# A change to a kernel

A Trainium2 kernel in Tile. Each change is traced through the code before it is run; then its result is given, and at the end why.

## The inputs

From the reference program:

~~~python
D_MODEL = 1024
BATCH = 1
SEQ = 128
DEPTH = 1
DEC_BATCH = 1
DEC_SEQ = 512
PAST_LEN = 128
GRID_W = 64
FFT_GROUPS = 4
FFT_GC = 128
FFT_W = FFT_GROUPS * FFT_GC
SGU_GROUPS = 4
SGU_GC = 128
SGU_W = SGU_GROUPS * SGU_GC
SGU_CHUNK = 128
GLA_H = 4
GLA_DK = 128
GLA_DV = 256
GLA_LR = 16
GLA_GATE_NORM = 16.0
GLA_CHUNK = 64
D_FF = 2816
N_BRANCH = 3
N_ADA = 6
LN_EPS = 1e-5
SPLITS = [FFT_W, SGU_W, SGU_W, GLA_H * GLA_DK, GLA_H * GLA_DK, GLA_H * GLA_DV, GLA_H * GLA_DV, 2 * GLA_LR, N_BRANCH * D_MODEL]
D_IN = sum(SPLITS)
kernel_name = "hybrid_fourier_sgu_gla_diffusion_step"
_first_inputs = setup_inputs
_narrow_inputs = setup_inputs
~~~

The reference program's inputs, by name, type and shape:

~~~text
x_prompt: float32 [1, 128, 1024]
x_sample: float32 [1, 512, 1024]
state_gla: float32 [1, 1, 2, 4, 128, 256]
c: float32 [1, 1024]
c_ctx: float32 [1024]
w_in: float32 [1, 1024, 7712]
b_merge: float32 [1, 3, 1024]
w_fft_out: float32 [1, 512, 1024]
sgu_g: float32 [1, 512]
sgu_ws: float32 [1, 4, 128, 128]
sgu_b: float32 [1, 4, 128]
w_sgu_out: float32 [1, 512, 1024]
gla_w2: float32 [1, 2, 16, 512]
gla_b: float32 [1, 2, 512]
gla_norm_g: float32 [1, 256]
w_gla_out: float32 [1, 1024, 1024]
w_o: float32 [1, 1024, 1024]
ln1_g: float32 [1, 1024]
ln1_b: float32 [1, 1024]
w_ada: float32 [1, 1024, 6144]
b_ada: float32 [1, 6144]
w_up: float32 [1, 1024, 5632]
w_dw: float32 [1, 3, 3, 2816]
b_dw: float32 [1, 2816]
w_down: float32 [1, 2816, 1024]
ln2_g: float32 [1, 1024]
ln2_b: float32 [1, 1024]
~~~

## The kernel

This version passes the check below. Parts that the changes do not touch are left out, as marked.

~~~python
import math
from contextlib import ExitStack
import numpy as np
import concourse.bass as bass
import concourse.tile as tile
from concourse import mybir
from concourse._compat import with_exitstack
F32 = mybir.dt.float32
F32R = mybir.dt.float32r
I32 = mybir.dt.int32
U32 = mybir.dt.uint32
AF = mybir.ActivationFunctionType
ALU = mybir.AluOpType
PSUM = bass.MemoryType.PSUM
P = 128
D = 1024
KT = D // P
TP = 128
TS = 512
T = TP + TS
NT = T // P
H = 4
DK = 128
DV = 256
LR = 16
CH = 64
DFF = 2816
NF = DFF // P
PARTS = [range(0, 6), range(6, 14), range(14, 22)]
N_CHUNKS = 152
VL = DV + 2 * LR
LAG = 11
AHEAD = 2
N3 = 1, 1, 0
U21 = 3
WARM = 36
HOOK = 2, 7
FFT_FILL = 8, 2
MANUAL3 = {mybir.EngineType.PE, mybir.EngineType.DVE, mybir.EngineType.Activation}
GRID_W = 64
GRID_H = TS // GRID_W
NFQ = 258
EPS = 1e-5
ALPHA = 2.0 ** 0.25
MAGIC = float(0x5F3759DF - 0x400000 - 0x40000000)
HALVES = ((0, 320), (320, 320))
TILES = ((0, 384), (384, 256))
C_A, C_U, C_SV, C_Q, C_K, C_V, C_R, C_LR, C_GM = 0, 512, 1024, 1536, 2048, 2560, 3584, 4608, 4640
PB_ADA, PB_MERGE, PB_GLAB, PB_GNORM, PB_SGUG, PB_BDW, PB_WDW = 0, 32, 56, 64, 66, 70, 92
N_PAR = PB_WDW + 9 * NF
CI_ID, CI_MF, CI_MB, CI_S2 = 0, 128, 256, 384
CI_SB = CI_S2 + 2 * KT
N_CST = CI_SB + 256
def pack_weights(w, plan):
    out = np.zeros((N_CHUNKS, P, 1024), np.float32)
    for n, s in enumerate(plan):
        if s[0] == "vl":
            for i, k in enumerate(range(3 * s[1], min(3 * s[1] + 3, KT))):
                rows = slice(k * P, (k + 1) * P)
                out[n, :, i * VL:i * VL + DV] = w["w_in"][rows, C_V:C_V + DV]
                out[n, :, i * VL + DV:(i + 1) * VL] = w["w_in"][rows, C_LR:C_LR + 2 * LR]
        elif s[0] == "w2":
            for r in range(3):
                for d in range(2):
                    out[n, r * 32 + d * LR:r * 32 + (d + 1) * LR, d * 512:(d + 1) * 512] = w["gla_w2"][d]
        elif s[0] == "cm":
# ... lines 67 to 87 left out
        for nh in range(2):
# ... lines 89 to 92 left out
def pack_params(w):
    def cols(v):
        v = v.reshape(-1)
        return v.reshape(v.size // P, P).T
    ba = w["b_ada"].reshape(6, D)
    gb = w["gla_b"].reshape(2, H, DK)
    return np.concatenate(
        [cols(ba[1]), cols(ba[0]), cols(ba[4]), cols(ba[3]), cols(w["b_merge"]), cols(gb),
         cols(w["gla_norm_g"]), cols(w["sgu_g"]), cols(w["b_dw"]), cols(w["w_dw"])],
        axis=1,
    )
def const_tables():
# ... lines 105 to 107 left out
    same = (m // CH) == (l // CH)
# ... lines 109 to 117 left out
    cs = np.concatenate([np.cos(a), np.sin(a)], axis=1)
    pr = np.concatenate([np.cos(a), -np.sin(a)], axis=1) / math.sqrt(TP * P)
    t = np.arange(TS)
    f = np.arange(NFQ)
# ... lines 122 to 125 left out
    f32 = np.float32
    return c, np.concatenate([cs, pr], axis=1).astype(f32), tk.astype(f32)
@with_exitstack
def layer_kernel(ctx, tc, wst, wada, par, cst, ftab, ttab, cond, x, state, sgub, wst_t, rows, bg, y, snew):
    nc = tc.nc
    V, A, PE = nc.vector, nc.scalar, nc.tensor
    plan = {}
    names = {"n": 0}
    def nm(s):
        names["n"] += 1
        return f"{s}_{names['n']}"
    cp = ctx.enter_context(tc.tile_pool(name="cp", bufs=1))
    strm = ctx.enter_context(tc.tile_pool(name="strm", bufs=2))
    hp = ctx.enter_context(tc.tile_pool(name="hp", bufs=16))
    gop = ctx.enter_context(tc.tile_pool(name="gop", bufs=16))
    mp = ctx.enter_context(tc.tile_pool(name="mp", bufs=8))
    pps = ctx.enter_context(tc.tile_pool(name="pps", bufs=2, space=PSUM))
    p1s = ctx.enter_context(tc.tile_pool(name="p1s", bufs=4, space=PSUM))
    def ppt(s="pp"):
        return pps.tile([P, 2, 512], F32, tag="pp", name=nm(s))
    def p1t(s="p1"):
        return p1s.tile([P, 512], F32, tag="p1", name=nm(s))
    def ht():
        return hp.tile([P, T], F32R, tag="h", name=nm("h"))
    def got(dt=F32R):
        return gop.tile([P, T], dt, tag="go", name=nm("go"))
    def mt():
        return mp.tile([P, T], F32, tag="m", name=nm("m"))
    def pv(pp):
        return pp[:, :, 0:320]
    def tv(t):
        return t.rearrange("p (a b) -> p a b", a=2)
    def low(out, src, hi):
        V.tensor_tensor(out, src, hi.bitcast(F32), op=ALU.subtract)
    def raw_chunk(src):
        r = strm.tile([P, 1024], F32, tag="raw", name=nm("raw"))
        nc.sync.dma_start(out=r, in_=src)
        return r
    def ada_chunk(pool, i):
        r = pool.tile([P, 4 * NFQ], F32, tag="rawa", bufs=2, name=nm("rawa"))
        nc.sync.dma_start(out=r[:, 0:1024], in_=wada[i])
        return r
    def raw_weights(*spec):
        i = plan.setdefault(spec, len(plan))
        return raw_chunk(wst[i])
    def chunk(*spec):
        return split(raw_weights(*spec))
    def split(r):
        wh = strm.tile([P, 1024], F32R, tag="wh", bufs=4, name=nm("wh"))
        wl = strm.tile([P, 1024], F32R, tag="wl", bufs=4, name=nm("wl"))
        A.copy(wh, r)
        low(wl, r, wh)
        return wh, wl
    def mm3(out, l, r, start, stop):
        PE.matmul(out, lhsT=l[0], rhs=r[0], start=start, stop=False)
        PE.matmul(out, lhsT=l[0], rhs=r[1], start=False, stop=False)
        PE.matmul(out, lhsT=l[1], rhs=r[0], start=False, stop=stop)
    def sl(pair, s):
        return pair[0][:, s], pair[1][:, s]
    def proj_cm(pp, w, acts, off=0):
        for _ in proj_steps(pp, w, acts, off):
            pass
    def proj_steps(pp, w, acts, off=0):
        n = len(acts)
        for o, (g0, gn) in zip((pp[:, 0], pp[:, 1]), HALVES):
            for k in range(n):
                mm3(o[:, 0:gn], sl(w, slice(off + k * P, off + (k + 1) * P)),
                    sl(acts[k], slice(g0, g0 + gn)), k == 0, k == n - 1)
                yield
    def proj_step(banks, w, acts, k):
        for o, (g0, gn) in zip(banks, HALVES):
            mm3(o[:, 0:gn], sl(w, slice(k * P, (k + 1) * P)), sl(acts[k], slice(g0, g0 + gn)),
                k == 0, k == KT - 1)
    def newton_steps(pool, var, n, pre, scale=1.0):
        hv = pool.tile([P, n], F32, tag=pre + "hv", name=nm(pre + "hv"))
        yy = pool.tile([P, n], F32, tag=pre + "y", name=nm(pre + "y"))
        tt = pool.tile([P, n], F32, tag=pre + "t", name=nm(pre + "t"))
# ... lines 203 to 218 left out
    def newton(pool, var, n, pre, scale=1.0):
        yy, steps = newton_steps(pool, var, n, pre, scale)
        for _ in steps:
            pass
        return yy
    def weave(*streams):
        streams = [iter(s_) for s_ in streams]
        while streams:
            for s_ in list(streams):
                try:
                    f = next(s_)
                except StopIteration:
                    streams.remove(s_)
                    continue
                if f is not None:
                    f()
    def stats(pool, src, pre):
        n = src.shape[1] // 512
        st = pool.tile([P, n, 6], F32, tag=pre + "st", name=nm(pre + "st"))
        mv = pool.tile([P, 2], F32, tag=pre + "mv", name=nm(pre + "mv"))
        for i in range(n):
            V.bn_stats(st[:, i, :], src[:, i * 512:(i + 1) * 512])
        V.bn_aggr(mv, st.rearrange("p a b -> p (a b)"))
        return mv[:, 0:1], newton(pool, mv[:, 1:2], 1, pre)
    def bc(ap, n):
        return ap.to_broadcast(list(ap.shape[:-1]) + [n])
    cs_t = cp.tile([P, CI_SB], F32, name="cst")
    par_t = cp.tile([P, N_PAR], F32, name="par")
# ... lines 247 to 249 left out
    half = cp.tile([P, 26], F32, name="half")
    mod = cp.tile([P, 2, KT, 4], F32, name="mod")
    sel16 = cs_t[:, CI_S2:CI_S2 + 2 * KT]
    csil_w = cp.tile([P, KT, 46], F32, name="csil")
    csil = csil_w[:, :, 14:46]
    Tz = [cp.tile([P, P], F32, name=f"tz{i}") for i in range(2)]
    Uz = [cp.tile([P, P], F32, name=f"uz{i}") for i in range(2)]
    def pcol(base, i):
        return par_t[:, base + i:base + i + 1]
    def ada_cm(pool, which, js, raws, pa):
        n = len(js)
        def step(j):
            e, r_ = js.index(j), raws(j)
            for i in range(2):
                for g in range(4):
                    r = 2 * g + i
                    PE.matmul(pa[32 * g:32 * g + 32, 0:256], lhsT=csil_w[:, r, 14 - 2 * e:46 - 2 * e],
                              rhs=r_[r // 4][:, (r % 4) * 256:(r % 4 + 1) * 256],
                              start=(e == 0 and i == 0), stop=(e == n - 1 and i == 1))
            if e == n - 1:
                part = pool.tile([P, 256], F32, tag="adap", bufs=1, name=nm("adap"))
                A.copy(part, pa[:, 0:256])
                return part
        def spread(part):
            pb = [pa[:, 256 + 16 * i:256 + 16 * i + 2 * n] for i in range(2)]
            for i in range(2):
                PE.matmul(pb[i], lhsT=part[:, i * P:(i + 1) * P], rhs=sel16[:, 0:2 * n], start=True, stop=True)
            for i in range(2):
                b0 = PB_ADA + 16 * which + 8 * i + js[0]
                o = mod[:, which, js[0]:js[0] + n, 2 * i:2 * i + 2]
                V.tensor_tensor(o, pb[i].rearrange("p (j c) -> p j c", c=2),
                                par_t[:, b0:b0 + n].rearrange("p (j c) -> p j c", c=1).to_broadcast([P, n, 2]),
                                op=ALU.add)
                if i == 0:
                    V.tensor_scalar(o, o, 1.0, None, op0=ALU.add)
        return step, spread
    def ada_row(pool, out, which, n0):
        pas, parts = {}, {}
        def products(nh, c, r):
            for i in range(2):
                for g in range(4):
                    PE.matmul(pas[nh][32 * g:32 * g + 32, c], lhsT=csil[:, 2 * g + i, :], rhs=r[g][i],
                              start=(i == 0), stop=(i == 1))
        def half(nh):
            pas[nh] = p1t("adar")
            products(nh, slice(0, 512), [ada_pair(n0 + nh * 4 + g) for g in range(4)])
        def quarter(nh, q, pool):
            if q == 0:
                pas[nh] = p1t("adar")
            c = slice(q * 256, (q + 1) * 256)
            r = pool.tile([P, 4, 2, 256], F32, tag="rawq", name=nm("rawq"))
            src = wada[n0 + nh * 4:n0 + nh * 4 + 4].rearrange("g p (i c) -> p g i c", i=2)
            for g in range(4):
                nc.sync.dma_start(out=r[:, g], in_=src[:, g, :, c])
            products(nh, c, [[r[:, g, i] for i in range(2)] for g in range(4)])
        def take(nh):
            parts[nh] = pool.tile([P, 512], F32, tag="adar", bufs=2, name=nm("adar"))
            if nh:
                V.tensor_copy(parts[nh], pas[nh])
            else:
                A.copy(parts[nh], pas[nh])
        def finish(nh):
            part = parts[nh]
            brow = pool.tile([2, 512], F32, tag="brow", bufs=1, name=nm("brow"))
            nc.sync.dma_start(out=brow, in_=bg[which, nh * 512:(nh + 1) * 512].partition_broadcast(2))
            hi = pool.tile([P, 512], F32R, tag="adah", bufs=1, name=nm("adah"))
            lo = pool.tile([P, 512], F32R, tag="adal", bufs=1, name=nm("adal"))
            V.tensor_tensor(part[0:2, :], part[0:2, :], brow, op=ALU.add)
            A.copy(hi, part)
            low(lo, part, hi)
            for cd in range(2):
                pb = p1t("adab")
                PE.matmul(pb, lhsT=selb[:, cd * P:(cd + 1) * P], rhs=hi, start=True, stop=False)
                PE.matmul(pb, lhsT=selb[:, cd * P:(cd + 1) * P], rhs=lo, start=False, stop=True)
                A.copy(out[:, cd, nh * 512:(nh + 1) * 512], pb)
        return half, quarter, take, finish
    def ada_pair(i):
        pair = [mt()[:, 0:512] for _ in range(2)]
        for e, r in enumerate(pair):
            nc.sync.dma_start(out=r, in_=wada[i, :, e * 512:(e + 1) * 512])
        return pair
    def norm_stats(pool, a, sums, junk, pre):
        nmu = pool.tile([P, 1], F32, tag=pre + "nmu", name=nm(pre + "nmu"))
        ssq = pool.tile([P, 1], F32, tag=pre + "ssq", name=nm(pre + "ssq"))
        if len(sums) == 2:
            V.tensor_scalar(nmu, sums[0], sums[1], -1.0 / D, op0=ALU.add, op1=ALU.mult)
        else:
            V.tensor_scalar(nmu, sums[0], -1.0 / D, None, op0=ALU.mult)
        A.activation(junk, a, AF.Square, bias=nmu, accum_out=ssq)
        return nmu, newton(pool, ssq, 1, pre, 1.0 / D)
    def modulate(hi, tmp, src, which, k, cd, eng):
        sc = mod[:, which, k, cd:cd + 1]
        sh = mod[:, which, k, 2 + cd:3 + cd]
        A.activation(hi, src, AF.Identity, bias=sh, scale=sc)
        if eng is A:
            A.activation(tmp, src, AF.Identity, bias=sh, scale=sc)
        else:
            V.tensor_scalar(tmp, src, sc, sh, op0=ALU.mult, op1=ALU.add)
    A.preload_act_table_set("natural_log_exp_and_others")
    first = {}
    with tc.tile_pool(name="p0", bufs=1, reuse_waits="tile") as p0:
        xa = p0.tile([P, NT, D], F32, name="xa")
        cc = p0.tile([P, KT, 2], F32, name="cc")
        ce = p0.tile([P, KT, 2], F32, name="ce")
        zero = p0.tile([P, P], mybir.dt.bfloat16, name="zero")
        raws = {}
        def load_ada(k):
            for i in range(2):
                r = p0.tile([P, 1024], F32, tag="wa", bufs=6, name=nm("wa"))
                nc.sync.dma_start(out=r, in_=wada[2 * k + i])
                raws[k, i] = r
        def load_first(name, spec):
            r = raw_weights(*spec)
            wh = strm.tile([P, 1024], F32R, tag="wh", bufs=4, name=nm("wh"))
            wl = strm.tile([P, 1024], F32R, tag="wl", bufs=4, name=nm("wl"))
            first[name] = wh, wl
            fill[name] = r
# ... lines 367 to 388 left out
        def col(tag, n=1):
            return p0.tile([P, n], F32, name=nm(tag))
        def fill_h(name):
            A.copy(first[name][0], fill[name])
        def fill_l(name):
            low(first[name][1], fill[name], first[name][0])
        def turn_x(t):
            pp = ppt("xT")
            flat = pp.rearrange("p a b -> p (a b)")
            for k in range(KT):
                PE.transpose(flat[:, k * P:(k + 1) * P], xa[:, t, k * P:(k + 1) * P], ident)
            return flat
        def turn_halves(t):
            out = [p1t("xT"), p1t("xT")]
            for k in range(KT):
                PE.transpose(out[k // 4][:, (k % 4) * P:(k % 4 + 1) * P], xa[:, t, k * P:(k + 1) * P], ident)
            return out
        def warm(o, n):
            for _ in range(n):
                PE.matmul(o[:, 0:P], lhsT=zero, rhs=zero, start=True, stop=True)
        def make_h(k):
            tmp = p0.tile([P, T], F32, tag="htmp", bufs=2, name=nm("htmp"))
            hi, lo = ht(), ht()
            c = slice(k * P, (k + 1) * P)
            modulate(hi[:, 0:TP], tmp[:, 0:TP], xa[:, 0, c], 0, k, 0, V)
            v4 = lambda a: a[:, TP:].rearrange("p (t n) -> p t n", n=P)
            modulate(v4(hi), v4(tmp), xa[:, 1:NT, c], 0, k, 1, V)
            low(lo, tmp, hi)
            h.append((hi, lo))
        def bn(t):
            st = p0.tile([P, 2, 6], F32, name=nm("st"))
            mv = col("mv", 2)
            ops = [lambda i=i: V.bn_stats(st[:, i, :], xa[:, t, i * 512:(i + 1) * 512]) for i in range(2)]
            return mv, ops + [lambda: V.bn_aggr(mv, st.rearrange("p a b -> p (a b)"))]
        def sums(t):
            s_ = col("sum")
            junk = p0.tile([P, D], mybir.dt.bfloat16, tag="junk", bufs=1, name=nm("junk"))
            A.activation(junk, xa[:, t, :], AF.Identity, accum_out=s_)
            return s_, col("nmu"), col("var")
        def squares(t, s_, nmu, var):
            V.tensor_scalar(nmu, s_, -1.0 / (32 * D), None, op0=ALU.mult)
            junk = p0.tile([P, D], mybir.dt.bfloat16, tag="junk", bufs=1, name=nm("junk"))
            A.activation(junk, xa[:, t, :], AF.Square, bias=nmu, scale=1.0 / 32, accum_out=var)
        def apply_v(t, mu, rs):
            V.tensor_scalar(xa[:, t, :], xa[:, t, :], mu, rs, op0=ALU.subtract, op1=ALU.mult)
        def apply_a(t, nmu, rs):
            V.tensor_scalar(nmu, nmu, 32.0, rs, op0=ALU.mult, op1=ALU.mult)
            A.activation(xa[:, t, :], xa[:, t, :], AF.Identity, bias=nmu, scale=rs)
        def ada_two(k, pa):
            return ada_cm(p0, 0, range(k, k + 2), lambda j: [raws[j, i] for i in range(2)], pa)
        with tc.manual_schedule(engines=MANUAL3):
            V.memset(zero, 0.0)
            V.memset(csil_w, 0.0)
# ... lines 442 to 450 left out
            r0, st = newton_steps(p0, mv0[:, 1:2], 1, "s0")
            weave(st, [lambda: V.tensor_scalar(ce, ce, 1.0, None, op0=ALU.add), lambda: V.reciprocal(ce, ce),
                       lambda: V.tensor_tensor(csil[:, :, 0:2], cc, ce, op=ALU.mult), None, None, None,
                       lambda: squares(1, *s1)])
            apply_v(0, mv0[:, 0:1], r0)
            t0 = turn_x(0)
# ... lines 457 to 461 left out
            mv4, ops = bn(4)
            weave(st1, st2, [None, lambda: squares(3, *s3)] + ops)
            apply_a(1, s1[1], r1)
            A.copy(xa[:, 0, :], t0)
            warm(wm, 72)
            r3, st3 = newton_steps(p0, s3[2], 1, "s3")
            r4, st4 = newton_steps(p0, mv4[:, 1:2], 1, "s4")
            weave([lambda: apply_v(2, mv2[:, 0:1], r2)], st3, st4)
            t2 = turn_halves(2)
            t1 = turn_x(1)
# ... lines 472 to 480 left out
            fill_h("vl0")
            part = ada(1)
            t3 = turn_x(3)
            fill_l("vl0")
            spread(part)
            A.copy(xa[:, 3, :], t3)
            warm(wm, WARM)
# ... lines 488 to 491 left out
            def v_step(k):
                w, c = first[f"vl{k // 3}"], k % 3 * VL
                for t in range(NT):
                    mm3(vb[t][:, 0:VL], sl(h[k], slice(t * P, (t + 1) * P)), sl(w, slice(c, c + VL)),
                        k == 0, k == KT - 1)
            def q_step(k):
                proj_step((qb[:, 0], qb[:, 1]), first["q"], h, k)
            def refill(name):
                fill_h(name)
                fill_l(name)
# ... lines 502 to 505 left out
            ada(2)
            part = ada(3)
            q_step(0)
            for k in range(1, KT):
                if k in (1, 3, 5):
                    spread(part)
                if k + 1 < KT:
                    make_h(k + 1)
# ... lines 514 to 518 left out
                if k < 5:
                    part = ada(k + 3)
                q_step(k)
                if k == 5:
# ... lines 523 to 533 left out
                elif k == 6:
                    wk0 = chunk("cm", "w_in", C_K)
    m, opened = [], {}
    fill = []
    def more(n):
        while n and fill:
            try:
                next(fill[0])
                n -= 1
            except StopIteration:
                fill.pop(0)
    def run(g):
        for _ in g:
            pass
    def gate_steps(branch, j, pool=None):
        w = chunk("cm", "w_in", C_GM + branch * D + j * P)
        pp = ppt("gm")
        yield from proj_steps(pp, w, h)
        g = pool.tile([P, T], F32, tag="gate", bufs=3, name=nm("gate")) if pool else mt()
        A.activation(tv(g), pv(pp), AF.Tanh, bias=half[:, branch * 8 + j:branch * 8 + j + 1], scale=0.5)
        opened[branch, j] = g
    def gate(pool, branch, j):
        if (branch, j) not in opened:
            run(gate_steps(branch, j, pool))
        return opened.pop((branch, j))
    oT = []
    with tc.tile_pool(name="pg", bufs=1, reuse_waits="tile") as pg:
        def tmp_t():
            return pg.tile([P, T], F32, tag="tmp", bufs=3, name=nm("tmp"))
        def c10(t):
            return t.rearrange("p (c l) -> p c l", l=CH)
        def c5(t):
            return t.rearrange("p (s c l) -> p s c l", c=2, l=CH)
        G, qs, ks, vs, sils, prep = {}, {}, {}, {}, {}, {}
        def gate_chain(hd, d):
# ... lines 569 to 573 left out
            c0 = hd * DK
            for z, (g0, gn) in zip(zs, HALVES):
                PE.matmul(z[:, 0:gn], lhsT=w2[d][0:96, c0:c0 + DK], rhs=lrs[0:96, g0:g0 + gn],
                          start=True, stop=True)
            yield
            bias = pcol(PB_GLAB, d * H + hd)
            e, lmin, g_ = tmp_t(), tmp_t(), got(F32)
            views = [(z[:, 0:gn], e[:, g0:g0 + gn], lmin[:, g0:g0 + gn]) for z, (g0, gn) in zip(zs, HALVES)]
            if d and not hd:
                views = [(pv(zp), tv(e), tv(lmin))]
            for z, e_, l_ in views:
# ... lines 585 to 597 left out
        def gates(hd, dirs=range(2)):
            for d in dirs:
                run(gate_chain(hd, d))
        def scaled(hd, which, banks):
            s_, store = ((DK ** -0.5, qs), (1.0, ks))[which]
            dst = pg.tile([P, T], F32, tag="qk"[which], bufs=2, name=nm("qk"))
            store[hd] = dst
            if isinstance(banks, tuple):
                for o, (g0, gn) in zip(banks, HALVES):
                    A.mul(dst[:, g0:g0 + gn], o[:, 0:gn], s_)
            else:
                A.mul(tv(dst), pv(banks), s_)
        def proj_qk(hd, which, w=None):
            if w is None:
                w = chunk("cm", "w_in", (C_Q, C_K)[which] + hd * DK)
            pp = ppt("qkp")
            yield from proj_steps(pp, w, h)
            scaled(hd, which, pp)
        def keep_v(t, o, copy):
            vt = pg.tile([P, DV], F32, tag=f"v{t}", bufs=2, name=nm("v"))
            copy(vt, o)
            return vt
        wvs, early = {}, {}
        def proj_v(hd, ts):
            if hd not in vs:
                wv = [early.pop(("v", hd, k0), None) or chunk("tm", "w_in", C_V + hd * DV, DV, k0)
                      for k0 in (0, 4)]
                wvs[hd] = [sl(wv[kk // 4], slice((kk % 4) * DV, (kk % 4 + 1) * DV)) for kk in range(KT)]
# ... lines 626 to 634 left out
        def proj_r(hd, i):
            w = early.pop(("r", hd, i), None) or chunk("cm", "w_in", C_R + hd * DV + i * P)
            pp = ppt("rp")
            yield from proj_steps(pp, w, h)
            sr = pg.tile([P, T], F32, tag="silr", bufs=2, name=nm("silr"))
            A.activation(tv(sr), pv(pp), AF.Tanh, scale=0.5)
            V.scalar_tensor_tensor(tv(sr), tv(sr), 1.0, pv(pp), op0=ALU.add, op1=ALU.mult)
            sils[hd, i] = sr
        def prepare_steps(hd):
            q, k = qs.pop(hd), ks.pop(hd)
            qx = pg.tile([P, NT, 6, CH], F32, tag="qx", name=nm("qx"))
# ... lines 646 to 648 left out
            for d in range(2):
                last = c10(g_[d])[:, :, CH - 1:CH] if d == 0 else c10(g_[d])[:, :, 0:1]
                dl.append(tmp_t())
                de.append(pg.tile([P, 2 * NT, 1], F32, tag="dec", bufs=4, name=nm("dec")))
# ... lines 653 to 665 left out
            for d in range(2):
                d2 = pg.tile([P, NT, 1], F32, tag="dec2", bufs=4, name=nm("dec2"))
# ... lines 668 to 682 left out
        def prepare(hd):
            run(prepare_steps(hd))
        os2 = {}
        def attend(hd, hooks=()):
# ... lines 687 to 689 left out
            S = [{}, {}]
            for d in range(2):
                s0 = pg.tile([P, DV], F32, tag=f"S{d}{1 if d == 0 else 4}", name=nm("S"))
# ... lines 693 to 695 left out
            def turn(s):
                p1 = p1t("kdTp")
                for d in range(2):
                    PE.transpose(p1[:, d * P:(d + 1) * P], kds[d][:, s * P:(s + 1) * P], ident)
                kdT[s] = pg.tile([P, 256], F32, tag="kdT", bufs=4, name=nm("kdT"))
                A.copy(kdT[s], p1[:, 0:256])
            def advance(d, s):
                p1 = p1t("dS")
                PE.matmul(p1[:, 0:DV], lhsT=kdT[s][:, d * P:(d + 1) * P], rhs=v[s], start=True, stop=True)
                if s == 0:
                    so = pg.tile([P, DV], F32, tag="jk", bufs=1, name=nm("so"))
                    A.copy(so, p1[:, 0:DV])
                    nc.sync.dma_start(out=snew[d, hd], in_=so)
                else:
                    n = s + 1 if d == 0 else s - 1
                    sn = pg.tile([P, DV], F32, tag=f"S{d}{n}", name=nm("S"))
                    V.scalar_tensor_tensor(sn, S[d][s], dec2[d][:, s], p1[:, 0:DV], op0=ALU.mult, op1=ALU.add)
                    S[d][n] = sn
            ats = {}
            def scores(s):
# ... lines 716 to 725 left out
                at = pg.tile([P, P], F32, tag="at", bufs=2, name=nm("at"))
                V.tensor_tensor(at, tz, uz, op=ALU.add)
                ats[s] = at
            ms = pg.tile([P, NT], F32, tag="ms", bufs=2, name=nm("ms"))
            os_ = {}
            def output(s):
                po = p1t("op")
                PE.matmul(po[:, 0:DV], lhsT=ats[s], rhs=v[s], start=True, stop=(s == 0))
                if s:
                    PE.matmul(po[:, 0:DV], lhsT=qx[:, s, 0:2, :], rhs=S[0][s], start=False, stop=False)
                    PE.matmul(po[:, 0:DV], lhsT=qx[:, s, 4:6, :], rhs=S[1][s], start=False, stop=True)
                ot = pg.tile([P, DV], F32, tag=f"o{s}", name=nm("o"))
                V.tensor_copy(ot, po[:, 0:DV])
                jk = pg.tile([P, DV], F32, tag="jk", bufs=1, name=nm("jk"))
                A.activation(jk, po[:, 0:DV], AF.Square, scale=1.0 / 16, accum_out=ms[:, s:s + 1])
                os_[s] = ot
            def go(*ops):
                for f, *a_ in ops:
                    f(*a_)
                more(1)
                hooks["n"] = hooks.get("n", 0) + 1
                if hooks["n"] in hooks:
                    gates(*hooks[hooks["n"]])
                    more(1)
# ... lines 750 to 768 left out
        def finish(hd):
            os_, ms = os2.pop(hd)
            rs = newton(pg, ms, NT, "go")
            for s in range(NT):
                V.tensor_scalar(os_[s], os_[s], rs[:, s:s + 1], None, op0=ALU.mult)
            prs = [p1t("oTp") for _ in range(3)]
            for s in range(NT):
                for i in range(2):
                    o = prs[i][:, s * P:(s + 1) * P] if s < 4 else prs[2][:, i * P:(i + 1) * P]
                    PE.transpose(o, os_[s][:, i * P:(i + 1) * P], ident)
            for i in range(2):
                sr = sils.pop((hd, i))
                for o, c in ((prs[i], slice(0, 512)), (prs[2][:, i * P:(i + 1) * P], slice(512, T))):
                    V.scalar_tensor_tensor(sr[:, c], o, half[:, 24 + i:25 + i], sr[:, c],
                                           op0=ALU.mult, op1=ALU.mult)
                hi, lo = got(), got()
                A.copy(hi, sr)
                low(lo, sr, hi)
                oT.append((hi, lo))
        with tc.manual_schedule(engines=MANUAL3):
            lr3, lrs = got(F32), got()
            lrT = [vlast[0:96, 1, 0:512], vlast[0:96, 0, 320:448]]
# ... lines 791 to 796 left out
            for t in range(NT):
                PE.transpose(lrT[t // 4][:, t % 4 * P:(t % 4 + 1) * P], lr3[:, t * 96:(t + 1) * 96], ident)
            kb = p1t("k"), p1t("k")
            for k in range(3):
                proj_step(kb, wk0, h, k)
            for o, c in zip(lrT, (slice(0, 512), slice(512, T))):
                A.copy(lrs[0:96, c], o)
                V.tensor_tensor(lrs[32:64, c], o[32:64], lrs[32:64, c].bitcast(F32), op=ALU.subtract)
# ... lines 805 to 808 left out
            vs[0] = [v0[t] for t in range(NT)]
            wq1 = chunk("cm", "w_in", C_Q + DK)
            chains = [gate_chain(0, d) for d in range(2)]
            for k in range(3, KT):
# ... lines 813 to 815 left out
            next(chains[0])
            wk1 = chunk("cm", "w_in", C_K + DK)
            next(chains[0])
            scaled(0, 1, kb)
            next(chains[1])
            early["r", 0, 0] = chunk("cm", "w_in", C_R)
            next(chains[1])
            prep_ = prepare_steps(0)
# ... lines 824 to 826 left out
            run(prep_)
            early["r", 0, 1] = chunk("cm", "w_in", C_R + P)
            run(proj_qk(1, 1, wk1))
        for hd in range(H):
# ... lines 831 to 835 left out
            else:
                fill += [gate_steps(2, j) for j in range(3)]
            with tc.manual_schedule(engines={mybir.EngineType.PE}):
                if hd == 0:
                    more(AHEAD)
                attend(hd, {HOOK[0]: (1, (0,)), HOOK[1]: (1, (1,))} if hd == 0 else {})
                while hd == 0 and len(fill) > 3:
                    more(1)
                more(LAG)
# ... lines 845 to 855 left out
    def merge(g, pp, j):
        if len(m) <= j:
            m.append(g)
            V.scalar_tensor_tensor(tv(g), tv(g), 1.0, pv(pp), op0=ALU.add, op1=ALU.mult)
        else:
            V.scalar_tensor_tensor(tv(g), tv(g), 1.0, pv(pp), op0=ALU.add, op1=ALU.mult)
            V.tensor_tensor(m[j], m[j], g, op=ALU.add)
    with tc.tile_pool(name="pf", bufs=1, reuse_waits="tile") as pf:
        for j in range(KT):
            g = gate(None, 2, j)
            w = chunk("cm", "w_gla_out", j * P)
            pp = ppt()
            proj_cm(pp, w, oT)
            merge(g, pp, j)
        ft = pf.tile([P, 512], F32, name="ftab")
        nc.sync.dma_start(out=ft, in_=ftab)
        csh = pf.tile([P, 256], F32R, name="csh")
        csl = pf.tile([P, 256], F32R, name="csl")
# ... lines 874 to 876 left out
        for i in range(2):
            r = pf.tile([P, 4 * NFQ], F32, tag="rawa", bufs=2, name=nm("ttr"))
            nc.sync.dma_start(out=r, in_=ttab[i])
            a = pf.tile([P, 4 * NFQ], F32R, name=f"tth{i}")
            b = pf.tile([P, 4 * NFQ], F32R, name=f"ttl{i}")
            A.copy(a, r)
            low(b, r, a)
            th.append(a)
            tl.append(b)
        af = []
        mixed = {}
        def mix_in(g):
            w = chunk("cm", "w_in", C_A + g * P)
            pp = ppt("fa")
            yield from proj_steps(pp, w, h)
            ah = pf.tile([P, T], F32R, tag="ah", bufs=1, name=nm("ah"))
            al = pf.tile([P, T], F32R, tag="al", bufs=1, name=nm("al"))
            A.copy(tv(ah), pv(pp))
            low(tv(al), pv(pp), tv(ah))
            mixed[g] = ah, al
        def channel_dft(g):
            pq = {}
            for t in (1, 2, 3, 4, 0):
# ... lines 900 to 903 left out
                if t == 0:
                    pr = pf.tile([P, 256], F32, tag="pq0", bufs=1, name=nm("pq0"))
                    A.copy(pr, p1[:, 0:256])
                    pq[t] = pr
                else:
                    ph = pf.tile([P, 256], F32R, tag=f"pqh{t}", bufs=1, name=nm("pqh"))
                    pl = pf.tile([P, 256], F32R, tag=f"pql{t}", bufs=1, name=nm("pql"))
# ... lines 911 to 914 left out
        def token_dft(pq):
            aft = pf.tile([P, T], F32, tag="aft", bufs=1, name=nm("aft"))
            uv = []
            for i in range(2):
                p1 = p1t("uv")
                for t in range(4):
                    c = slice(t * NFQ, (t + 1) * NFQ)
                    mm3(p1[:, 0:NFQ], sl(pq[1 + t], slice(i * P, (i + 1) * P)), (th[i][:, c], tl[i][:, c]),
                        t == 0, t == 3)
                uv.append(p1)
            p1 = p1t("up")
            for i in range(2):
                PE.matmul(p1[:, 0:P], lhsT=pq[0][:, i * P:(i + 1) * P], rhs=ft[:, 256 + i * P:256 + (i + 1) * P],
                          start=(i == 0), stop=(i == 1))
            us = pf.tile([P, NFQ], F32, tag="us", bufs=1, name=nm("us"))
# ... lines 930 to 935 left out
            low(lo, aft, hi)
            af.append((hi, lo))
        with tc.manual_schedule(engines={mybir.EngineType.PE}):
            run(mix_in(0))
            fill += [mix_in(g) for g in range(1, 4)] + [gate_steps(0, j, pf) for j in range(2)]
            for g in range(4):
# ... lines 942 to 944 left out
                token_dft(pq)
                while g < 3 and g + 1 not in mixed:
                    more(1)
            more(100)
        w2_ = None
        for j in range(KT):
            if j == 0:
                ada, spread = ada_cm(pf, 1, range(KT), lambda j: [ada_chunk(pf, 16 + 2 * j + i) for i in range(2)],
                                     p1t("ada"))
            part = ada(j)
            if j == KT - 1:
                spread(part)
            g = gate(pf, 0, j)
            if j % 2 == 0:
                w2_ = chunk("cm2", "w_fft_out", j * P)
            pp = ppt()
            proj_cm(pp, w2_, af, off=(j % 2) * 512)
            merge(g, pp, j)
    wo = {}
    def wide(*spec):
        r = raw_weights(*spec)
        out = []
        for nh in range(2):
            c = r[:, nh * 512:(nh + 1) * 512]
            hi, lo = got()[:, 0:512], got()[:, 0:512]
            A.copy(hi, c)
            low(lo, c, hi)
            out.append((hi, lo))
        return out
    def halves(w):
        return [sl(w, slice(i * 512, (i + 1) * 512)) for i in range(2)]
    def wo_wide(kk):
        wo[kk] = wide("tm", "w_o", 0, 1024, kk)
    def wo_chunk(kk):
        wo[kk] = halves(chunk("tm", "w_o", 0, 1024, kk))
    late = ctx.enter_context(tc.tile_pool(name="late", bufs=1, reuse_waits="tile"))
    selb = late.tile([P, 256], F32R, name="selb")
    r = strm.tile([P, 1024], F32, tag="raw", name=nm("raw"))
    nc.sync.dma_start(out=r[:, 0:256], in_=cst[:, CI_SB:])
    A.copy(selb, r[:, 0:256])
    g1 = late.tile([P, 2, D], F32, tag="g12", name="g1")
    _, ada_quarter, ada_take, ada_finish = ada_row(late, g1, 0, 32)
    with tc.tile_pool(name="psg", bufs=1, reuse_waits="tile") as pq_:
        wsT = pq_.tile([P, 4, P], F32, name="wsT")
        nc.sync.dma_start(out=wsT, in_=wst_t)
        sb_bc = pq_.tile([P, 4, P], F32, name="sbbc")
        nc.sync.dma_start(out=sb_bc, in_=sgub.partition_broadcast(P))
        wv = [chunk("tm", "w_in", C_SV, 512, 2 * g) for g in range(4)]
        vn = []
        for t in range(NT):
# ... lines 995 to 999 left out
            vt = pq_.tile([P, 512], F32, tag=f"sv{t}", name=nm("sv"))
            A.activation(vt, p1, AF.Gelu_apprx_tanh)
            mu, rs = stats(pq_, vt, "sg")
            V.tensor_scalar(vt, vt, mu, rs, op0=ALU.subtract, op1=ALU.mult)
            vn.append(vt)
        pr = []
        for g in range(4):
            w = chunk("cm", "w_in", C_U + g * P)
            pp = ppt()
            proj_cm(pp, w, h)
            u = pq_.tile([P, T], F32, tag="u", bufs=2, name=nm("u"))
# ... lines 1011 to 1013 left out
            for t in range(NT):
                PE.matmul(flat[:, t * P:(t + 1) * P], lhsT=vn[t][:, g * P:(g + 1) * P], rhs=wsT[:, g, :],
                          start=True, stop=True)
            vm = pq_.tile([P, T], F32, tag="vm", bufs=2, name=nm("vm"))
# ... lines 1018 to 1024 left out
            low(lo, u, hi)
            pr.append((hi, lo))
        for j in range(KT):
            if j % 2 == 0:
# ... lines 1029 to 1033 left out
            if j % 2 == 0:
                w2_ = chunk("cm2", "w_sgu_out", j * P)
            pp = ppt()
            proj_cm(pp, w2_, pr, off=(j % 2) * 512)
            merge(g, pp, j)
            if j >= 5 and j < 7:
                wo_wide(j - 5)
    mm_ = []
    for j in range(KT):
        hi, lo = ht(), ht()
        A.mul(hi, m[j], 0.5)
        V.scalar_tensor_tensor(lo, m[j], 0.5, hi.bitcast(F32), op0=ALU.mult, op1=ALU.subtract)
        mm_.append((hi, lo))
    accp = ctx.enter_context(tc.tile_pool(name="acc", bufs=1, reuse_waits="tile"))
    acc = [accp.tile([P, D], F32, name=f"acc{t}") for t in range(NT)]
# ... lines 1049 to 1052 left out
    with tc.tile_pool(name="pl", bufs=1, reuse_waits="tile") as pl:
        lng = pl.tile([P, D], F32, name="lng")
        lnb = pl.tile([P, D], F32, name="lnb")
        nc.sync.dma_start(out=lng, in_=rows[0].partition_broadcast(P))
        nc.sync.dma_start(out=lnb, in_=rows[1].partition_broadcast(P))
        pso = {}
        def mix(t, order, part=range(KT)):
            if part[0] == 0:
                pp = ppt("wo")
                pso[t] = [pp[:, 0], pp[:, 1]]
            for n in part:
                kk = order[n]
                for nh in range(2):
                    mm3(pso[t][nh], sl(mm_[kk], slice(t * P, (t + 1) * P)), wo[kk][nh], n == 0, n == KT - 1)
        sums = {}
        def evac(t, part=range(2)):
            cd = 0 if t == 0 else 1
            if part[0] == 0:
                xt = pl.tile([P, D], F32, tag="xr", bufs=2, name=nm("xr"))
                nc.sync.dma_start(out=xt, in_=x[t * P:(t + 1) * P, :])
                sums[t] = pl.tile([P, 3], F32, tag="sums", bufs=3, name=nm("sums")), xt
            sm_, xt = sums[t]
            a = acc[t]
            for nh in part:
                c = slice(nh * 512, (nh + 1) * 512)
                V.tensor_tensor(a[:, c], pso[t][nh], g1[:, cd, c], op=ALU.mult)
                V.scalar_tensor_tensor(a[:, c], xt[:, c], ALPHA, a[:, c], op0=ALU.mult, op1=ALU.add,
                                       accum_out=sm_[:, nh:nh + 1])
        def norm(t):
            a = acc[t]
            sm_, xt = sums[t]
            nm2 = pl.tile([P, 1], F32, tag="nm2", bufs=2, name=nm("nm2"))
            for pre in ("s1", "s2"):
                nmu = pl.tile([P, 1], F32, tag=pre + "nmu", bufs=2, name=nm(pre + "nmu"))
                ssq = pl.tile([P, 1], F32, tag=pre + "ssq", bufs=2, name=nm(pre + "ssq"))
# ... lines 1088 to 1110 left out
        def turn_xn(t0, t1, ks):
            n = (t1 - t0) * P
            p1 = p1t("xT2")
            for i, k in enumerate(ks):
                for t in range(t0, t1):
                    PE.transpose(p1[:, i * n + (t - t0) * P:i * n + (t - t0 + 1) * P],
                                 xn[t][k // 4][:, (k % 4) * P:(k % 4 + 1) * P], ident)
            return {k: p1[:, i * n:(i + 1) * n] for i, k in enumerate(ks)}
        def channel(t0, t1, k, src, eng):
            n = (t1 - t0) * P
            c = slice(t0 * P, t1 * P)
            if k == len(h2):
                h2.append((got(), got()))
            tmp = pl.tile([P, 256], F32, tag="htmp", bufs=4, name=nm("htmp"))
            hi, lo = h2[k]
            modulate(hi[:, c], tmp[:, 0:n], src[k], 1, k, 0 if t0 == 0 else 1, eng)
            low(lo[:, c], tmp[:, 0:n], hi[:, c])
        def open_up(j, i):
            if j == 2:
# ... lines 1130 to 1137 left out
                return
            w = chunk("cm", "w_up", i * DFF + j * P)
            if j == 0:
                pp = ppt("up")
# ... lines 1142 to 1144 left out
        def land(j, i, gi):
            if (j, i) not in landed:
                landed[j, i] = hp.tile([P, T], F32, tag="h", name=nm("land"))
            g0, gn = TILES[gi]
            A.copy(landed[j, i][:, g0:g0 + gn], up[j, i][1][gi][:, 0:gn])
        def first_up(gi, i, ks=range(KT), js=range(2)):
            g0, gn = TILES[gi]
            for k in ks:
                for j in js:
                    w, o = up[j, i]
                    if gi == len(o):
                        o.append(p1t("up"))
                    mm3(o[gi][:, 0:gn], w[k] if j == 2 else sl(w, slice(k * P, (k + 1) * P)),
                        sl(h2[k], slice(g0, g0 + gn)), k == 0, k == KT - 1)
        g2 = late.tile([P, 2, D], F32, tag="g12", name="g2")
# ... lines 1160 to 1172 left out
        order = [4, 5, 6, 7, 0, 1, 2, 3]
        t0 = lambda k, e: channel(0, 1, k, x0, e)
        t1 = lambda k, e: channel(1, 3, k, x1, e)
        def tick(n):
            for _ in range(n):
                for g in list(back):
                    if next(g, back) is back:
                        back.remove(g)
        with tc.manual_schedule(engines=MANUAL3):
            mix(4, order, range(0, 6))
            evac(3)
# ... lines 1184 to 1214 left out
            first_up(0, 1)
            back.append(norm(4))
            tick(2)
            open_up(2, 0)
# ... lines 1219 to 1223 left out
            first_up(0, 1, range(U21), (2,))
            tick(3)
            land(2, 0, 0)
            tick(99)
            def last_channels(k):
                x3 = turn_xn(3, 5, (k, k + 1))
                for e in range(2):
                    channel(3, 5, k + e, x3, V if e else A)
            for k in range(0, KT, 2):
                last_channels(k)
                if k == 2:
                    first_up(0, 1, range(U21, KT), (2,))
                    ada_take(1)
                    land(2, 1, 0)
            first_up(1, 0, range(KT), (0,))
            first_up(1, 1, range(KT), (0,))
            for i in range(2):
                land(0, i, 1)
                land(0, i, 0)
            first_up(1, 0, range(KT), (1,))
            ada_finish(0)
            first_up(1, 1, range(KT), (1,))
            land(1, 0, 1)
            land(1, 1, 1)
            first_up(1, 0, range(KT), (2,))
            ada_finish(1)
            first_up(1, 1, range(KT), (2,))
            land(2, 0, 1)
            land(2, 1, 1)
    with tc.tile_pool(name="pu", bufs=1, reuse_waits="tile") as pu:
        lng = pu.tile([P, D], F32, name="lng2")
        lnb = pu.tile([P, D], F32, name="lnb2")
        nc.sync.dma_start(out=lng, in_=rows[2].partition_broadcast(P))
        nc.sync.dma_start(out=lnb, in_=rows[3].partition_broadcast(P))
        def expand(j):
            at = []
            for i in range(2):
                if (j, i) in landed:
                    a = landed.pop((j, i))
                else:
                    a = mt()
                    w = chunk("cm", "w_up", i * DFF + j * P)
                    pp = ppt("up")
                    proj_cm(pp, w, h2)
                    A.copy(tv(a), pv(pp))
                at.append(a)
            a, gt = at
            cv = mt()
            def tap(r, c):
                return pcol(PB_WDW, (r * 3 + c) * NF + j)
            V.tensor_scalar(cv, a, tap(1, 1), pcol(PB_BDW, j), op0=ALU.mult, op1=ALU.add)
            for c, (o0, o1, i0) in ((0, (1, TP, 0)), (2, (0, TP - 1, 1))):
                V.scalar_tensor_tensor(cv[:, o0:o1], a[:, i0:i0 + o1 - o0], tap(1, c), cv[:, o0:o1],
                                       op0=ALU.mult, op1=ALU.add)
            ag = a[:, TP:].rearrange("p (r c) -> p r c", c=GRID_W)
            cg = cv[:, TP:].rearrange("p (r c) -> p r c", c=GRID_W)
            for r in range(3):
                for c in range(3):
                    if r == 1 and c == 1:
                        continue
                    r0, r1 = max(0, 1 - r), GRID_H - max(0, r - 1)
                    c0, c1 = max(0, 1 - c), GRID_W - max(0, c - 1)
                    V.scalar_tensor_tensor(cg[:, r0:r1, c0:c1],
                                           ag[:, r0 + r - 1:r1 + r - 1, c0 + c - 1:c1 + c - 1],
                                           tap(r, c), cg[:, r0:r1, c0:c1], op0=ALU.mult, op1=ALU.add)
            A.activation(cv, cv, AF.Gelu_apprx_tanh)
            V.tensor_tensor(cv, cv, gt, op=ALU.mult)
            hi, lo = ht(), ht()
            A.copy(hi, cv)
            low(lo, cv, hi)
            return hi, lo
        def contract(pr, ws, t, c0, cn, first, accum=None):
            cd = 0 if t == 0 else 1
            p1 = p1t("dn")
            n = len(pr)
            o = c0 % 512
            for i in range(n):
                mm3(p1[:, 0:cn], sl(pr[i], slice(t * P, (t + 1) * P)), sl(ws[i // 2][i % 2], slice(o, o + cn)),
                    i == 0, i == n - 1)
            c = slice(c0, c0 + cn)
            ftmp = pu.tile([P, 512], F32, tag="ftmp", bufs=2, name=nm("ftmp"))
            V.tensor_tensor(ftmp[:, 0:cn], p1[:, 0:cn], g2[:, cd, c], op=ALU.mult)
            if accum is None:
                V.scalar_tensor_tensor(acc[t][:, c], acc[t][:, c], ALPHA if first else 1.0, ftmp[:, 0:cn],
                                       op0=ALU.mult, op1=ALU.add)
            else:
                V.scalar_tensor_tensor(acc[t][:, c], ftmp[:, 0:cn], 1.0, acc[t][:, c], op0=ALU.mult, op1=ALU.add,
                                       accum_out=accum)
        for part in PARTS[:-1]:
            pr = []
            for j in part:
                pr.append(expand(j))
            for nh in range(2):
                ws = [halves(chunk("tm", "w_down", nh * 512, 512, j)) for j in part[::2]]
                for t in range(NT):
                    contract(pr, ws, t, nh * 512, 512, part is PARTS[0])
        part = PARTS[-1]
        pr = [expand(j) for j in part]
        ws = [[halves(chunk("tm", "w_down", 0, 512, j)) for j in part[::2]],
              [wide("tm", "w_down", 512, 512, j) for j in part[::2]]]
        sums, stat = {}, {}
        def finish(t, nmu, steps):
            a = acc[t]
            halves_ = [slice(i * 512, (i + 1) * 512) for i in range(2)]
            rs, st = steps
            weave(st, [None, None] + [
                lambda c=c: V.scalar_tensor_tensor(a[:, c], a[:, c], nmu, lng[:, c], op0=ALU.add, op1=ALU.mult)
                for c in halves_])
            for c in halves_:
                V.scalar_tensor_tensor(a[:, c], a[:, c], rs, lnb[:, c], op0=ALU.mult, op1=ALU.add)
                nc.sync.dma_start(out=y[t * P:(t + 1) * P, c], in_=a[:, c])
        def last_down(t, nh):
            if t < NT - 1:
                if nh == 0:
                    sums[t] = pu.tile([P, 2], F32, tag="sums", bufs=NT, name=nm("sums"))
                sm_ = sums[t]
                contract(pr, ws[nh], t, nh * 512, 512, False, sm_[:, nh:nh + 1])
                if nh == 0:
                    return
                junk = pu.tile([P, D], mybir.dt.bfloat16, tag="junk", bufs=1, name=nm("junk"))
                nmu = pu.tile([P, 1], F32, tag="nmu", bufs=2, name=nm("nmu"))
                ssq = pu.tile([P, 1], F32, tag="ssq", bufs=2, name=nm("ssq"))
                V.tensor_scalar(nmu, sm_[:, 0:1], sm_[:, 1:2], -1.0 / D, op0=ALU.add, op1=ALU.mult)
                A.activation(junk, acc[t], AF.Square, bias=nmu, accum_out=ssq)
                finish(t, nmu, newton_steps(pu, ssq, 1, "s3", 1.0 / D))
                return
            if nh == 0:
                stat["st"] = pu.tile([P, 4, 6], F32, name="st4")
            st = stat["st"]
            for i in range(2):
                c0 = nh * 512 + i * 256
                contract(pr, ws[nh], t, c0, 256, False)
                V.bn_stats(st[:, 2 * nh + i, :], acc[t][:, c0:c0 + 256])
            if nh:
                mv = pu.tile([P, 2], F32, name="mv4")
                nmu = pu.tile([P, 1], F32, tag="nmu", bufs=2, name=nm("nmu"))
                V.bn_aggr(mv, st.rearrange("p a b -> p (a b)"))
                V.tensor_scalar(nmu, mv[:, 0:1], -1.0, None, op0=ALU.mult)
                finish(t, nmu, newton_steps(pu, mv[:, 1:2], 1, "s3"))
        for t, nh in [(0, 0), (1, 0), (0, 1), (1, 1)] + [(t, nh) for t in range(2, NT) for nh in range(2)]:
            last_down(t, nh)
    assert len(plan) == N_CHUNKS
    return list(plan)
def kernel(**inputs):
# ... lines 1368 to 1391 left out
    for name, v in ins.items():
        v = np.ascontiguousarray(v)
        arrays[f"in_{name}"] = v
        args.append(nc.dram_tensor(f"in_{name}", v.shape, mybir.dt.from_np(v.dtype), kind="ExternalInput").ap())
    args.append(nc.dram_tensor("out_y", (T, D), F32, kind="ExternalOutput").ap())
    args.append(nc.dram_tensor("out_s", (2, H, DK, DV), F32, kind="ExternalOutput").ap())
    with tile.TileContext(nc) as tc:
        plan = layer_kernel(tc, *args)
    arrays["in_wst"] = pack_weights(w, plan)
# ... lines 1401 to 1404 left out
~~~

## The check

Each version is built for the chip and then run in the instruction-level simulator with its race detector on. The run must end, and the outputs must be finite and agree with the reference within bounds. A version can fail by a data race, a semaphore race, a deadlock, NaN or inf, wrong values, a read of memory that it has not written, or a refusal by the build. The simulator fills memory that was never written with NaN and refuses most reads of bytes that still belong to an earlier tile. Tile gives a tile its slot at its first write; tiles of one tag take their slots in the order in which the code first writes them, while other ready work may be reordered; a deadlock over slots is found when the kernel is built.

## Change 1, to the kernel above

~~~diff
--- before.py
+++ after.py
@@ -1318,9 +1318,10 @@
                 for t in range(NT):
                     contract(pr, ws, t, nh * 512, 512, part is PARTS[0])
         part = PARTS[-1]
-        pr = [expand(j) for j in part]
-        ws = [[halves(chunk("tm", "w_down", 0, 512, j)) for j in part[::2]],
-              [wide("tm", "w_down", 512, 512, j) for j in part[::2]]]
+        pr = [expand(j) for j in part[:-1]]
+        ws = [[halves(chunk("tm", "w_down", 0, 512, j)) for j in part[::2]]]
+        pr.append(expand(part[-1]))
+        ws.append([wide("tm", "w_down", 512, 512, j) for j in part[::2]])
         sums, stat = {}, {}
         def finish(t, nmu, steps):
             a = acc[t]
~~~

### Trace

1. The diff has one hunk, in the last part of the down projection.
 - `pr = [expand(j) for j in part[:-1]]`: expands j = 14..20 instead of 14..21. Touches tags "h", "m", "raw", "wh", "wl" and PSUM "pp".
 - `ws = [[halves(chunk("tm", "w_down", 0, 512, j)) for j in part[::2]]]`: the same four chunks (j = 14, 16, 18, 20), now ahead of the last expand. Touches "raw", "wh", "wl".
 - `pr.append(expand(part[-1]))`: j = 21, after those chunks.
 - `ws.append([wide(...)])`: unchanged content. Touches "raw" and "go".

2. Values and indices. `part` is `range(14, 22)`, so `part[:-1]` has 7 entries and the append makes 8, in the order 14..21. `ws[0]` and `ws[1]` hold the same lists as before. `contract` uses `ws[i // 2][i % 2]` for i = 0..7, so four entries of two halves still fit. No value changes.

3. Plan order. `raw_weights` does `i = plan.setdefault(spec, len(plan))`, and `pack_weights(w, plan)` runs over the finished plan. The w_down chunks now get lower numbers than the two w_up chunks of j = 21. Both sides follow the same dictionary and the number of specs is the same, so `assert len(plan) == N_CHUNKS` is unaffected.

4. Tag "h" has bufs=16. Each expand takes two `ht()`; eight expands hold 16 slots by the end, as before. The previous part's pairs are read by contracts written earlier, so they release. Tag "m" has bufs=8, with three tiles per expand, each dead after its `A.copy(hi, cv)` and `low`. Neither tag is held by the moved chunks.

5. Tag "go" has bufs=16. `h2` holds 8 pairs, 16 tiles. `wide` is called 4 times with 2 halves of 2 tiles, 16 in all, and needs h2's slots. The last reader of h2 is `proj_cm(pp, w, h2)` in expand(21), which is still written before the wides. That order is kept and closes this place.

6. Tags "wh" and "wl" have `bufs=4` in `split`. Does expand(21) allocate there? It does if (21, 0) is not in `landed`; the calls of `land` name only j = 0, 1, 2, so expand(21) runs `w = chunk("cm", "w_up", i * DFF + j * P)` for i = 0 and 1, i.e. two more wh and two more wl tiles.
 By hand:
 - expand(20) takes two wh slots, read by its own projections and then released.
 - chunk j=14, 16, 18, 20 of w_down take wh slots 1 to 4, and likewise wl.
 - expand(21), i = 0: a fifth wh tile, first written by `A.copy(wh, r)`. It needs the slot of chunk j=14.

7. Who releases the chunk of j=14? Its readers are the matmuls `mm3(p1[:, 0:cn], sl(pr[i], ...), sl(ws[i // 2][i % 2], ...))` with i = 0 and 1, in every `last_down(t, 0)` for t = 0..4, the last being t = 4 with two 256-column pieces. All of them are written after expand(21).

8. Could those readers run early and free the slot? Matmuls i = 0, 1 of t = 0 need only pr[0] and pr[1], so in principle other ready work may move ahead. But the slot needs every reader, including t = 2, 3, 4. PSUM tag "p1" has bufs=4. The first four p1 tiles in written order are (0,0), (1,0), (0,1), (1,1); the tile of (2,0) is the fifth. It needs (0,0)'s bank, which is released after `V.tensor_tensor(ftmp[:, 0:cn], p1[:, 0:cn], g2[:, cd, c], op=ALU.mult)`. That read needs the finished sum, whose i = 7 matmuls read pr[7], the result of expand(21).

9. The cycle: expand(21)'s `A.copy(wh, r)` waits for the slot of w_down chunk 14. That slot waits for the contract of t = 2. That contract waits for the p1 bank of (0,0), whose evacuation waits for the matmul on pr[7]. pr[7] waits for `proj_cm` in expand(21), which waits for that same `A.copy(wh, r)`. No reordering opens it, since tiles of one tag are first written in code order.

10. Could another wh slot serve instead? All four belong to w_down chunks 14, 16, 18 and 20, and each has its readers in the same contracts, those of `last_down(t, 0)` for t = 0..4. The "wl" tag is in the same state. Before the change the wides followed these chunks and use only "raw" and "go", so nothing asked for a fifth wh while the four were held.

11. Earlier parts: `PARTS[1]` also holds four chunks, but its contracts follow directly with all its pairs expanded, so its slots come free before expand(14). That place closes. Tag "raw" (bufs=2) is released after each split, up to the blocked one.

12. Weighing: indices, plan and the other tags hold. The one fault is the slot cycle on "wh" with four slots held across expand(21), present on every schedule and met while the build allocates slots, before any value exists. Forecast: deadlock over slots, found when the kernel is built.

Verdict before the run: it deadlocks (chance of passing: 3 in 100).

### Result

The version deadlocked.

~~~text
DeadlockException: Deadlock detected!
Tile wh_1594_11076 (needed by I-11078, InstTensorCopy from kernel.py::176) is waiting for a slot of tag 'wh' of pool 'strm' (bufs=4); all of that tag's slots are held by wh_1581_11051, wh_1584_11057, wh_1587_11063, wh_1590_11069.
Tile raw_1605_11205 (needed by I-11206, InstDMACopy from kernel.py::162) is waiting for a slot of tag 'raw' of pool 'strm' (bufs=2); all of that tag's slots are held by raw_1593_11074, raw_1598_11131.
If the tiles on a line above must be live at the same time, raise bufs= for their tag or give some of them another tag.
  line 1399, in kernel: with tile.TileContext(nc) as tc:
~~~

## Trying a fix

Steps 6 to 9 found it: wh_1594 is the first weight tile of expand(21), and wh_1581, 1584, 1587 and 1590 are the four early w_down chunks. The raw line follows from it. A repair can leave expand(21) one wh/wl slot; deferring one chunk adds no SBUF.

~~~diff
--- before.py
+++ after.py
@@ -1320,6 +1320,7 @@
         part = PARTS[-1]
         pr = [expand(j) for j in part[:-1]]
-        ws = [[halves(chunk("tm", "w_down", 0, 512, j)) for j in part[::2]]]
+        ws = [[halves(chunk("tm", "w_down", 0, 512, j)) for j in part[:-2:2]]]
         pr.append(expand(part[-1]))
+        ws[0].append(halves(chunk("tm", "w_down", 0, 512, part[-2])))
         ws.append([wide("tm", "w_down", 512, 512, j) for j in part[::2]])
         sums, stat = {}, {}
~~~

Chunks 14, 16 and 18 hold three of four slots. Both weight tiles of expand(21) take turns in the fourth, each freed by projections that need no contract; chunk 20 takes it last. The list order is again 14, 16, 18, 20, the specs stay 152, and no buffer grows. The wides still follow the last reader of h2. The remaining risk is a second slot wait, on "raw" or "m", that the first hid; that looks small. Chance of passing: 94 in 100.

The patched version passed the check.

The run confirms that three early chunks leave enough room for both `w_up` tiles of `expand(21)` on `wh` and `wl`; the patched version was not run on a chip. The patch cures the fault. It gives up one part of the change: the load and split of chunk 20 stand after `expand(21)` again. The two edits were tested together. The feared second wait on "raw" or "m" did not appear.

## Why change 1 failed

The rule that decides the case is that a slot stays held until every reader of its tile is done, while a tag is served in code order. It rests on the text of the check and on the message. Before the change, `expand(21)` stood ahead of all four chunks: its weight tiles were freed by its own projections, and `pr[7]` could be finished before any `contract` needed it.

On a chip. The build stops while the instructions are being ordered, so no program exists and nothing reaches a chip.

The trace in hindsight. The forecast of the trace was right, by the true cause. Steps 6 to 9 decided it, and the patched version bears them out: with one chunk deferred, the same projections pass.

Step 8, "It needs (0,0)'s bank", is too narrow, and step 9 repeats it in "waits for the p1 bank of (0,0)": tag `p1` has four interchangeable slots, and any freed one would serve (2,0). The cycle stands because (0,0), (1,0), (0,1) and (1,1) all end on `pr[7]`.

Step 6 takes `landed` to hold only j = 0, 1, 2 from the printed `land` calls, with some lines of that block left out; the fifth `wh` tile in the message settles that (21, 0) was not landed.

To carry over. When weight loads are moved ahead of a computation, count the tiles of their tag that stay held until that computation's result is used, and check whether the computation itself allocates from the same tag: four held of `bufs=4` leaves none for it.
